# A change to a kernel

A Trainium2 kernel in raw Bass. Each change is traced through the code before it is run; then its result is given, and at the end why.

## The inputs

From the reference program:

~~~python
D_MODEL = 2048
BATCH = 1
SEQ = 256
DEPTH = 1
N_META = 16
CHUNK = 64
MIX_WIDTH = D_MODEL
GLA_WIDTH = MIX_WIDTH // 2
POOL_WIDTH = MIX_WIDTH - GLA_WIDTH
GLA_HEADS = 4
GLA_DV = GLA_WIDTH // GLA_HEADS
GLA_DK = GLA_DV // 2
GLA_KW = GLA_HEADS * GLA_DK
GATE_RANK = 16
GATE_TAU = 16.0
POOL_WINDOWS = (2, 4, 8, 16)
POOL_GROUPS = len(POOL_WINDOWS)
POOL_GC = POOL_WIDTH // POOL_GROUPS
D_FF = 4 * D_MODEL
EPS = 1e-6
SPLIT_POINTS = (
    GLA_KW,
    2 * GLA_KW,
    2 * GLA_KW + GLA_WIDTH,
    2 * GLA_KW + 2 * GLA_WIDTH,
    2 * GLA_KW + 2 * GLA_WIDTH + GATE_RANK,
)
D_IN = 2 * GLA_KW + 2 * GLA_WIDTH + GATE_RANK + POOL_WIDTH
HEAD_DIM = 128
N_HEADS_DSA = 8
N_HEADS_MOBA = 8
KV_LATENT = 256
IDX_HEADS = 16
IDX_DIM = 64
DSA_TOPK_MAX = 256
MOBA_BLOCK = 256
MOBA_TOPK_MAX = 3
N_MEM = 256
N_HEADS_MEM = 4
D_FF_2 = -(-8 * D_MODEL // (3 * 256)) * 256
ATTN_Q_BLOCK = 128
MOBA_Q_BLOCK = 64
DSA_WIDTH = N_HEADS_DSA * HEAD_DIM
MEM_WIDTH = N_HEADS_MEM * HEAD_DIM
def setup_inputs(seed=0):
    out = dict(first_inputs(seed))
    for name, value in second_inputs(seed + 1).items():
        if name != "x":
            out[name + "_2"] = value
    return out
def setup_inputs(seed=0):
    import zlib
    import numpy as np
    out = dict(_drawn_inputs(seed))
    spreads = {}
    factors = {'norm1_w': 2.793,
     'gate_b': 3.238,
     'gla_norm_w': 6.375,
     'norm2_w': 3.283,
     'b_gate_2': 8.0,
     'kv_norm_g_2': 8.0,
     'idx_k_norm_g_2': 8.0,
     'idx_k_norm_b_2': 8.0}
    for name, (base, spread) in spreads.items():
        noise = np.random.default_rng([zlib.crc32(name.encode()), seed]).standard_normal(out[name].shape)
        drawn = base * np.exp(spread * noise) if base else spread * noise
        out[name] = __import__('jax').numpy.asarray(drawn.astype(out[name].dtype))
    for name, factor in factors.items():
        out[name] = (out[name] * factor).astype(out[name].dtype)
    return out
~~~

## The kernel

This version passes the check below. Parts that the changes do not touch are left out, as marked.

~~~python
from contextlib import ExitStack
import concourse.bass as bass
from concourse import mybir
F32 = mybir.dt.float32
F32R = mybir.dt.float32r
ACT = mybir.ActivationFunctionType
ALU = mybir.AluOpType
AX = mybir.AxisListType
P = 128
D = 2048
DC = D // P
SEQ = 256
# ... lines 13 to 27 left out
IDX_H, IDX_D = 16, 64
# ... lines 29 to 39 left out
SEEN = (slice(0, P), slice(P, P + SEQ))
# ... lines 41 to 51 left out
B_WI = B_KI + IDX_D
# ... lines 53 to 101 left out
        at = [("dsa_o", beat - 2)]
    else:
        at = [("dsa_s", beat), ("dsa_t", beat - 1)]
    return [(name, j) for name, j in at if 0 <= j < H_DSA]
def moba_beat(beat, slot):
    at = [("moba_s", beat), ("moba_t", beat - 1)] if slot == 0 else [("moba_o", beat - 1)]
# ... lines 108 to 111 left out
def program(nc, A, out):
    ph, steps = plan()
    with ExitStack() as ctx:
# ... lines 115 to 121 left out
        def sem(name):
            return ctx.enter_context(nc.semaphore(name))
# ... lines 124 to 126 left out
        w_hi = sb("w_hi", [P, CUT, PIECE], F32R)
        w_lo = sb("w_lo", [P, CUT, PIECE], F32R)
        x_rows = sb("xa", [P, EVEN + DC * PAIR], F32R)
        xa = x_rows[:, EVEN:].rearrange("p (c n) -> p c n", c=DC)[:, :, 0:2 * LOW_AT].rearrange("p c (a n) -> p c a n", a=2)[:, :, :, 0:TOK]
        x_even = x_rows[:, EVEN:EVEN + DC * 2 * SEQ].rearrange("p (c a n) -> p c a n", c=DC, a=2)
        x_held = x_rows[:, HELD:HELD + DC * 2 * SEQ].rearrange("p (c a n) -> p c a n", c=DC, a=2)
        ht = sb("ht", [P, 2, D])
        k_mem = sb("k_mem", [P, H_MEM, SEQ])
        v_mem = sb("v_mem", [P, 2, H_MEM * P])
        ident = sb("ident", [P, P])
        ones = sb("ones", [P, P])
        vec = sb("vec", [P, 194])
        ut = sb("ut", [P, 2, SEQ])
        rt = sb("rt", [P, 2, SEQ])
        mean = sb("mean", [P, TOK])
        rsb = sb("rsb", [P, 2, SEQ])
        rstd = sb("rstd", [P, TOK])
        rows = sb("rows", [P, 2, P])
        small = sb("small", [P, 32])
        sb("edge", [P, 8])
        xb = over("xb", [P, FF_CH, 2, SEQ])
        def even_rows(name, n):
            v = over(name, [P, EDGE + n * 2 * SEQ])
            return v[:, EDGE:].rearrange("p (c a n) -> p c a n", c=n, a=2)
        xk = even_rows("xk", DC)
        xh = even_rows("xh", DC)
        xm = even_rows("xm", DC)
        xf = even_rows("xf", FF_CH)
        xd = over("xd", [P, DC, 2, 264])
        pad = nc.sbuf_tensor("pad", [P, 16384], F32R)
        pad.__enter__()
        xo = over("xo", [P, 8, 2, SEQ])
        pad.__exit__(None, None, None)
        pad = nc.sbuf_tensor("pad_rows", [P, 18432], F32R)
        pad.__enter__()
        row_w = over("row_w", [P, D])
        pad.__exit__(None, None, None)
        pad = nc.sbuf_tensor("pad_toks", [P, 16128], F32R)
        pad.__enter__()
        row_x = over("row_x", [P, SEQ])
        pad.__exit__(None, None, None)
        R = sb("region", [P, 20480])
        def reg(off, *shape, parts=P):
            size = 1
            for s in shape:
                size *= s
            v = R[0:parts, off:off + size]
            if len(shape) == 2:
                v = v.rearrange("p (a b) -> p a b", a=shape[0])
            if len(shape) == 3:
                v = v.rearrange("p (a b c) -> p a b c", a=shape[0], b=shape[1])
            return v
        ps = ctx.enter_context(nc.psum_tensor("ps", [P, 8, 512], F32))
        meta_tok = reg(8224, D, parts=META)
        mem_tok = reg(12288, 2, D)
        x_norm = reg(16384, 2, D)
        meta_sq = mem_tok[0:META, 0]
        gs, gt = reg(0, GLA_H, TOK), reg(1088, GLA_H, TOK)
        e_pos, e_neg, e_end = reg(2176, GLA_H, TOK), reg(3264, GLA_H, TOK), reg(4352, GLA_H, TOK)
        q_dec, k_inv, k_end = reg(5440, GLA_H, TOK), reg(6528, GLA_H, TOK), reg(7616, GLA_H, TOK)
        vT = reg(8704, 8, TOK)
        r_silu = reg(15104, 8, SEQ)
        pu = reg(12928, 8, TOK)
        S = reg(15104, GLA_H, NCH, GLA_DV)
        reset = reg(15104, GLA_H, TOK)
        v_meta = reg(19200, 1024, parts=META)
        ke_meta = rt[0:META].rearrange("p a b -> p (a b)")
        glr = mean[0:GATE_RANK]
        gw2 = ut[0:GATE_RANK].rearrange("p a b -> p (a b)")
        v_tok = reg(0, 2, 1024)
        ke_tok = reg(3264, 2, 512)
        sc = reg(4352, 2, GLA_H, P)
        oT = reg(8704, 8, SEQ)
        o_sq = reg(15104, 8, SEQ)
        o_ss = reg(17152, GLA_H, SEQ)
        o_rs = reg(18176, GLA_H, SEQ)
        win_a, win_b = reg(0, 2, TOK), reg(544, 2, TOK)
        pool_y = reg(2048, 8, SEQ)
        pool_w = reg(10880, 8, 256)
        qd, qi = reg(0, 8, SEQ), reg(2048, 8, SEQ)
# ... lines 207 to 213 stand in the diff
        uk_t, kh = reg(6144, H_DSA, 256), reg(10528, H_DSA, SEQ)
        vh = reg(14624, H_DSA * P), reg(19456, H_DSA * P)
        hb = reg(15648, TRI)
        sb_s = reg(16384, 2, 512)
        sb_pt = reg(17408, 2, 512)
        dist, distc = reg(18432, TRI), reg(18944, TRI)
        qm = reg(2048, 8, SEQ)
        km = reg(4096, 8, SEQ)
        vmo = reg(6144, 2, 1024)
        gates = reg(8192, DC, 2, SEQ)
        wfin = reg(0, D)
        m2 = reg(2048, 2, SEQ)
        lng, ln_rows = reg(12032, D), reg(14080, D)
        qx = reg(10880, H_MEM, SEQ)
        O_MEM = 17
        sq8 = st[:, 0:8].rearrange("p (a b) -> p a b", a=2)
        bn = st[:, 0:48].rearrange("p (a b c) -> p a b c", a=2, b=4)
        mv = st[:, 48:52].rearrange("p (a b) -> p a b", a=2)
        sd, rs, nm, r2 = st[:, 52:54], st[:, 54:56], st[:, 56:58], st[:, 58:60]
        n1s = st[:, 60:63]
        w_low, x_low = st[:, 72:73], st[:, 73:74]
        of_mean = {l: st[:, 74 + 2 * (l == 2):75 + 2 * (l == 2)] for l in range(3)}
        of_one = {l: st[:, 75 + 2 * (l == 2):76 + 2 * (l == 2)] for l in range(3)}
        rsa = st[:, 78:80]
        gb = st[:, 64:72].rearrange("p (a b) -> p a b", a=4)
        dg = ut[:].rearrange("p a (b n) -> p (a b) n", b=2)
        loaded = [sem(f"loaded{i}") for i in range(RAW)]
        hi_made, lo_made = sem("hi_made"), sem("lo_made")
        piece_done = sem("piece_done")
        bank_free = [sem(f"bank_free{i}") for i in range(BANKS)]
        step_done = sem("step_done")
        side_free = [sem(f"side_free{i}") for i in range(BANKS)]
        rows_in = sem("rows_in")
        consts = sem("consts")
        first_in = sem("first_in")
        mem_in = [sem(f"mem_in{s}") for s in range(4)]
        x_in, meta_in, gw_in = sem("x_in"), sem("meta_in"), sem("gw_in")
        memhi = sem("memhi")
        sums = sem("sums")
        squares = sem("squares")
        root = sem("root")
        normed = sem("normed")
        turned_hi = sem("turned_hi")
        diag, spread = sem("diag"), sem("spread")
        lng_hi, lng_lo = sem("lng_hi"), sem("lng_lo")
        wfin_in, ln_in = sem("wfin_in"), sem("ln_in")
        row_consts, rows_zero = sem("row_consts"), sem("rows_zero")
        row_w_hi, row_w_made = sem("row_w_hi"), sem("row_w_made")
        row_x_raw, row_x_hi, row_x_made = sem("row_x_raw"), sem("row_x_hi"), sem("row_x_made")
        gained, h_scaled = sem("gained"), sem("h_scaled")
        mem_inv = sem("mem_inv")
        half_done, end_cols = sem("half_done"), sem("end_cols")
        act_half, side_copied, up_squared = sem("act_half"), sem("side_copied"), sem("up_squared")
        re_sum, re_scaled, re_line, re_hi, re_lo, ff_half = sem("re_sum"), sem("re_scaled"), sem("re_line"), sem("re_hi"), sem("re_lo"), sem("ff_half")
        xb_hi, xb_lo = sem("xb_hi"), sem("xb_lo")
        pool_hi = sem("pool_hi")
        oa_hi, oa_lo = sem("oa_hi"), sem("oa_lo")
        merged, merged_hi, merged_lo = sem("merged"), sem("merged_hi"), sem("merged_lo")
        q_lined, qx_made = sem("q_lined"), sem("qx_made")
        g_lined, u_lined, silu_made, ff_made = sem("g_lined"), sem("u_lined"), sem("silu_made"), sem("ff_made")
        gate_z, gate_g, gate_e = sem("gate_z"), sem("gate_g"), sem("gate_e")
        gla_hi, gla_lo = sem("gla_hi"), sem("gla_lo")
        gate_made = sem("gate_made")
        kcentered = sem("kcentered")
        sc_zero, sc_masked = sem("sc_zero"), sem("sc_masked")
        pool_in, uk_in, pool_ready = sem("pool_in"), sem("uk_in"), sem("pool_ready")
        idx_acc = sem("idx_acc")
        kdup_ready, kdup_in = sem("kdup_ready"), sem("kdup_in")
        score_ready, score_cut, sel_ready, sel_cut = sem("score_ready"), sem("score_cut"), sem("sel_ready"), sem("sel_cut")
        dist_ready = sem("dist_ready")
        smax, sexp, pnorm = sem("smax"), sem("sexp"), sem("pnorm")
        out_done = sem("out_done")
        act_chain, dve_chain, pool_chain = sem("act_chain"), sem("dve_chain"), sem("pool_chain")
        ONE_TILE = [ph["glr"].b0, ph["glr"].b0 + 1, ph["dsa"].b0 + 2, ph["dsa"].b0 + 3]
        block = ctx.enter_context(nc.Block())
        SUMS = {"n1": 0, "on": 1, "nf": 2, "ckv": 3, "l0": 4, "l1": 5, "l2": 6}
        SQS = {"n1": 0, "on": 3, "n2": 4, "nf": 12, "ckv": 20, "kvar": 21}
        ROOTS = {name: n for n, name in enumerate(("n1", "on", "nf", "ckv", "kvar", "l0", "l1", "l2"))}
        DIAG = {"nf": 0, "l0": 1, "l1": 2, "l2": 3}
        HALVES = {"r": 0, "ffn": 8}
        TURNED = {"xT": 0, "n2T": 16, "nfT": 24, "l0T": 32, "l1T": 40}
        XB = {"mlp": 0, "ffn": 64}
        NORMED = {"n1": 0, "ckv": 6}
        HEADS = {"dsa": 0, "moba": H_DSA, "mem": H_DSA + H_MOBA}
        TURN_W = {"n2T": V_N2, "nfT": V_FIN, "l0T": V_LG, "l1T": V_LG + 16}
        TURN_TO = {"n2T": x_even, "nfT": x_even, "l0T": xd, "l1T": xa}
        def step_bank(key):
            n = steps[key]
            return ps[:, BANKS + n % BANKS, :]
        def tile_ps(ts, n):
            return ps[:, ts % BANKS, 0:n]
        def wait_tile_taken(eng, ts, td=0):
            eng.wait_ge(bank_free[ts % BANKS], td + (ts // BANKS + 1))
        def wait_tiles_taken(eng, end):
            for t in range(end - BANKS, end):
                wait_tile_taken(eng, t)
        def wait_step_taken(eng, key):
            n = steps[key]
            eng.wait_ge(side_free[n % BANKS], n // BANKS + 1)
        def taken(ins, key):
            ins.then_inc(side_free[steps[key] % BANKS], 1)
        def bank_for_step(eng, key):
            n = steps[key] - BANKS
            if n >= 0:
                eng.wait_ge(side_free[n % BANKS], n // BANKS + 1)
        def cols(g):
            return slice(512 * g, 512 * g + 512)
        def ln_cols(l):
            return vec[:, V_LG:V_LG + 96].rearrange("p (k l c) -> p l c k", k=2, l=3)[:, l]
        @block.sync
        def _(sp):
            mem_v, x_v = A["mem_2"][0].rearrange("(b p) n -> p b n", p=P), A["x"][0].rearrange("(b p) n -> p b n", p=P)
            def mem_part(s):
                sp.dma_start(mem_tok[:, :, 512 * s:512 * s + 512], mem_v[:, :, 512 * s:512 * s + 512]).then_inc(mem_in[s], 16)
            def load(bs, bd, srcs):
                if not (isinstance(bd, int) and bs + bd < RAW):
                    sp.wait_ge(lo_made, bd * 2 + (2 * (bs - RAW) + 2))
                for dst, src in srcs:
                    sp.dma_start(dst, src).then_inc(loaded[bs % RAW], 32 // len(srcs))
            def chunked(w):
                return w.rearrange("(c p) n -> p c n", p=P)
            def narrow(bs):
                return raw[:, bs % RAW].rearrange("p (c n) -> p c n", c=8)
            def broad(bs):
                return raw[:, bs % RAW].rearrange("p (c n) -> p c n", c=4)
            def pairs(b0, w, col, n_pairs):
                v = chunked(w)
                if n_pairs == 1:
                    for kb in range(2):
                        load(b0 + kb, 0, [(narrow(b0 + kb), v[:, 8 * kb:8 * kb + 8, col:col + 256])])
                    return
                with sp.Fori(0, n_pairs // 2) as i:
                    for q in range(2):
                        for kb in range(2):
                            bs = b0 + 2 * q + kb
                            load(bs, i * 4, [(narrow(bs), v[:, 8 * kb:8 * kb + 8, bass.ds(i * 512 + (col + q * 256), 256)])])
            def single(b0, w, col):
                for kb in range(2):
                    load(b0 + kb, 0, [(raw[:, (b0 + kb) % RAW, 0:PIECE].rearrange("p (c n) -> p c n", c=8),
                                       chunked(w)[:, 8 * kb:8 * kb + 8, col:col + P])])
            def groups(b0, w, col, n_groups, fours=FOURS):
                v = chunked(w)
                n = len(fours)
                for g in range(n_groups):
                    for k, c in enumerate(fours):
                        bs = b0 + n * g + k
                        load(bs, 0, [(broad(bs), v[:, c[0]:c[0] + 4, col + 512 * g:col + 512 * g + 512])])
            kvv = chunked(A["w_kv_mem_2"][0])
            b = ph["kvk"].b0
            for k, before in enumerate(((0,), (2,), (3,), ())):
# ... lines 364 to 417 left out
            wfi, wfo = chunked(A["w_ffn_in_2"][0]), chunked(A["w_ffn_out_2"][0])
            with sp.Fori(0, FF_GROUPS) as g:
                with sp.Fori(0, 11) as i:
                    for q in range(2):
                        for kb in range(2):
                            bs = ph["ffn"].b0 + 2 * q + kb
                            load(bs, g * 68 + i * 4,
                                 [(narrow(bs)[:, :, u * P:u * P + P],
                                   wfi[:, 8 * kb:8 * kb + 8, bass.ds(g * FF_CH * P + i * 256 + (u * D_FF2 + q * P), P)])
                                  for u in range(2)])
                with sp.Fori(0, 2) as i:
                    for q in range(2):
                        for k, c in enumerate(FF_FOURS):
                            bs = ph["ffn"].b0 + 44 + 6 * q + k
                            load(bs, g * 68 + i * 12, [(broad(bs)[:, 0:len(c)], wfo[:, bass.ds(g * FF_CH + c[0], len(c)),
                                                                                   bass.ds(i * 1024 + q * 512, 512)])])
            o_v = out[0].rearrange("(b p) n -> p b n", p=P)
            for tb in range(2):
                for g in range(4):
                    if tb == 0:
                        wait_step_taken(sp, ("l2o", g))
                    else:
                        wait_tile_taken(sp, ph["end"].t0 + g)
                    sp.dma_start(o_v[:, tb, cols(g)], ht[:, tb, cols(g)]).then_inc(out_done, 16)
            sp.wait_ge(out_done, 8 * 16)
        @block.gpsimd
        def _(pool):
            chain = [0]
            def link(ins):
                chain[0] += 1
                ins.then_inc(pool_chain, 1)
                pool.wait_ge(pool_chain, chain[0])
            link(nc.gpsimd.memset(ident[:], 0.0))
            nc.gpsimd.affine_select(out=ident[:], in_=ident[:], compare_op=ALU.not_equal, fill=1.0, base=0,
                                    pattern=[[-1, P]], channel_multiplier=1).then_inc(consts, 1)
            nc.gpsimd.memset(ones[:], 1.0).then_inc(consts, 1)
            nc.gpsimd.memset(st[:], 1.0).then_inc(consts, 1)
            link(nc.gpsimd.memset(rows[:], 0.0))
            n_rows = 0
            for t, r0, src in (
                (0, V_N1, A["norm1_w"][0]), (0, V_N2, A["norm2_w"][0]), (0, V_FIN, A["final_norm_w"]),
                (0, V_GB, A["gate_b"][0]), (0, V_GLA, A["gla_norm_w"][0]), (0, V_PS, A["pool_scale"][0]),
                (0, V_KVN, A["kv_norm_g_2"][0]),
                (0, V_BG, A["b_gate_2"][0].rearrange("a n -> (a n)")),
                (1, V_LG - 96, A["ln_g_2"][0].rearrange("a n -> (a n)")),
                (1, V_LB - 96, A["ln_b_2"][0].rearrange("a n -> (a n)")),
            ):
                n = src.shape[0] // P
                pool.dma_start(rows[r0:r0 + n, t, :], src.rearrange("(c p) -> c p", p=P)).then_inc(rows_in, 16)
                n_rows += 1
            for r0, src in ((V_IG - 96, A["idx_k_norm_g_2"]), (V_IB - 96, A["idx_k_norm_b_2"])):
                pool.dma_start(rows[r0:r0 + 1, 1, 0:IDX_D], src).then_inc(rows_in, 16)
                n_rows += 1
            assert n_rows == 12
            pool.dma_start(meta_tok, A["meta_tokens"]).then_inc(meta_in, 16)
            pool.dma_start(gw2, A["gate_w2"][0]).then_inc(gw_in, 16)
            def before_token(dst, src, fill, tb):
                return nc.gpsimd.affine_select(out=dst[:, SEEN[tb]], in_=src[:, SEEN[tb]], compare_op=ALU.is_ge, fill=fill, base=P * tb,
                                               pattern=[[-1, P * tb + P]], channel_multiplier=1)
            def rows_of(col, value, first, last):
                link(nc.gpsimd.memset(col, value))
                link(nc.gpsimd.affine_select(out=col, in_=col, compare_op=ALU.is_ge, fill=0.0, base=-first, pattern=[[0, 1]], channel_multiplier=1))
                link(nc.gpsimd.affine_select(out=col, in_=col, compare_op=ALU.is_ge, fill=0.0, base=last, pattern=[[0, 1]], channel_multiplier=-1))
            for col, at in ((w_low, (1, 4)), (x_low, (2, 5))):
                link(nc.gpsimd.memset(col, 0.0))
                for n in at:
                    link(nc.gpsimd.affine_select(out=col, in_=col, compare_op=ALU.not_equal, fill=-1.0, base=-n, pattern=[[0, 1]],
                                                 channel_multiplier=1))
            for l, scale in ((0, ALPHA), (2, 1.0)):
                rows_of(of_mean[l], scale, 0, 2)
                rows_of(of_one[l], scale, 3, 5)
            nc.gpsimd.memset(small[:, 12:13], 0.0).then_inc(row_consts, 1)
            wait_step_taken(pool, ("keT", 2))
            pool.dma_start(pool_w, A["pool_w"][0].rearrange("g (c p) d -> p (g c) d", p=P)).then_inc(pool_in, 16)
            nc.gpsimd.memset(R[:, 4352:4352 + 1024], 0.0).then_inc(sc_zero, 1)
            for tb in range(2):
                wait_step_taken(pool, ("sc", tb))
                nc.gpsimd.affine_select(out=sc[:, tb], in_=sc[:, tb], compare_op=ALU.is_ge, fill=0.0, base=0,
                                        pattern=[[0, GLA_H], [1, P]], channel_multiplier=-1).then_inc(sc_masked, 1)
            wait_step_taken(pool, ("nfT", 7))
# ... lines 498 to 509 stand in the diff
            pool.wait_ge(sel_ready, 1)
            for tb in range(2):
                before_token(mbias, mbias, NEG, tb).then_inc(sel_cut, 1)
            pool.wait_ge(oa_lo, 4)
            pool.dma_start(wfin, A["final_norm_w"].partition_broadcast(P)).then_inc(wfin_in, 16)
            pool.wait_ge(merged_lo, DC)
            nc.gpsimd.memset(ln_rows, 0.0).then_inc(rows_zero, 1)
            pool.wait_ge(rows_zero, 1)
            for l in range(3):
                g_row, b_row = A["ln_g_2"][0][l], A["ln_b_2"][0][l]
                if l > 0:
                    pool.wait_ge(gained, 8 * l)
                    pool.wait_ge(row_w_made, l)
                pool.dma_start(lng, g_row.partition_broadcast(P)).then_inc(ln_in, 16)
                pool.dma_start(ln_rows[0:3], g_row.partition_broadcast(3)).then_inc(ln_in, 16)
                pool.dma_start(ln_rows[3:6], b_row.partition_broadcast(3)).then_inc(ln_in, 16)
        @block.tensor
        def _(pe):
            side = [None]
            def slot():
                if side[0] is not None:
                    next(side[0], None)
            def finish():
                for _ in side[0]:
                    pass
                side[0] = None
            def done(ins):
                ins.then_inc(step_done, 1)
            def open_tile(t, td):
                if not (isinstance(td, int) and t + td < BANKS):
                    pe.wait_ge(bank_free[t % BANKS], td + t // BANKS)
            def pair(bs, bd, ts, td, rhs, n, blocks=EIGHTS, ready=None, one=False, between=None, wide=False):
                for bi, chunks in enumerate(blocks):
                    for half in range(2):
                        p = 2 * (bs + bi) + half
                        opens, closes = bi + half == 0, bi == len(blocks) - 1 and half == 1
                        pe.wait_ge(lo_made, bd * 2 + (p + 1))
                        for u in range(1 if one else 2):
                            if opens:
                                open_tile(ts + u, td)
                            if opens and u == 1 and between is not None:
                                between()
                            o = tile_ps(ts + u, 2 * SEQ if wide else n)
                            for ci, c in enumerate(chunks[4 * half:4 * half + 4]):
                                if ready is not None and u == 0:
                                    ready(c)
                                w = slice(P * ci, P * ci + P) if one else slice(256 * ci + P * u, 256 * ci + P * u + P)
                                hi, lo = w_hi[:, p % CUT, w], w_lo[:, p % CUT, w]
                                x = rhs(c)
                                x_hi, x_lo = x[:, 0], x[:, 1]
                                if wide:
                                    nc.tensor.matmul(o, hi, x.rearrange("p a n -> p (a n)"), start=opens and ci == 0, stop=False)
                                    ins = nc.tensor.matmul(o[:, 0:SEQ], lo, x_hi, start=False, stop=closes and ci == 3)
                                    continue
                                nc.tensor.matmul(o, hi, x_hi, start=opens and ci == 0, stop=False)
                                nc.tensor.matmul(o, hi, x_lo, start=False, stop=False)
                                ins = nc.tensor.matmul(o, lo, x_hi, start=False, stop=closes and ci == 3)
                        ins.then_inc(piece_done, 1)
                        slot()
            def row_product(o, tb, g, stop):
                return nc.tensor.matmul(o, row_x[:, P * tb:P * tb + P], row_w[:, cols(g)], start=True, stop=stop)
            def rows_ready(l):
                pe.wait_ge(row_x_made, l + 1)
                pe.wait_ge(row_w_made, l + 1)
            def broad_piece(p, pd, ts, td, lhs, chunks, opens, closes, ready=None, seed=None):
                pe.wait_ge(lo_made, pd + (p + 1))
                for tb in range(2):
                    if opens:
                        open_tile(ts + tb, td)
                    o = tile_ps(ts + tb, 512)
                    if opens and seed is not None:
                        row_product(o, tb, seed, False)
                    for ci, c in enumerate(chunks):
                        if ready is not None and tb == 0:
                            ready(c)
                        hi, lo = w_hi[:, p % CUT, 512 * ci:512 * ci + 512], w_lo[:, p % CUT, 512 * ci:512 * ci + 512]
                        x_hi, x_lo = lhs(c, tb)
                        nc.tensor.matmul(o, x_hi, hi, start=opens and ci == 0 and seed is None, stop=False)
                        nc.tensor.matmul(o, x_hi, lo, start=False, stop=False)
                        ins = nc.tensor.matmul(o, x_lo, hi, start=False, stop=closes and ci == len(chunks) - 1)
# ... lines 590 to 806 left out
                pe.wait_ge(pool_in, 16)
                for g in range(POOL_G):
                    for _ in range((2, 2, 5, 3)[g]):
                        yield
                    pe.wait_ge(pool_ready, g + 1)
                    for dt in range(2):
                        key = ("pool", 2 * g + dt)
                        bank_for_step(pe, key)
                        for c in range(2):
                            ins = nc.tensor.matmul(step_bank(key)[:, 0:SEQ], pool_w[:, 2 * g + c, dt * P:dt * P + P], pool_y[:, 2 * g + c],
                                                   start=c == 0, stop=c == 1)
                        done(ins)
            side[0] = pool_side()
            straight(ph["r"], 0, 4, from_tokens, SEQ)
            finish()
            def ready_mix(c):
                if c >= 8:
                    wait_step_taken(pe, ("pool", c - 8))
                elif c % 4 == 0:
                    pe.wait_ge(gla_lo, c // 4 + 1)
            side[0] = turns("n2T", ph["out"].t0)
            groups(ph["out"], held(xm), POOL_FIRST, ready_mix)
            finish()
            def last_turns(name, t0):
                turn(name, 6, t0)
                turn(name, 7, t0)
            def mlp_up(g, i):
                for q in range(2):
                    pair(f.b0 + 2 * q, g * 32 + i * 4, f.t0 + 2 * q, g * 6 + i, from_even, SEQ, wide=True)
            def mlp_down(g, i):
                def hidden(c):
                    pe.wait_ge(xb_lo, g * 16 + (XB["mlp"] + c + 1))
                for q in range(2):
                    group(f.b0 + 16 + 4 * q, g * 32 + i * 8, f.t0 + 16 + 2 * q, g * 6 + i, held(xh),
                          ready=hidden if isinstance(i, int) and i + q == 0 else None)
            def n2_side():
                last_turns("n2T", ph["out"].t0)
                yield
            f = ph["mlp"]
            side[0] = n2_side()
            straight(f, 0, 2, from_even, SEQ, ready=turned("n2T"), wide=True)
            finish()
            run(f, 2, 6, from_even, SEQ, wide=True)
            mlp_down(0, 0)
            mlp_down(0, 1)
            with pe.Fori(1, UP_GROUPS - 1) as g:
                with pe.Fori(0, 4) as i:
                    mlp_up(g, i)
                mlp_down(g, 0)
                mlp_down(g, 1)
            g = UP_GROUPS - 1
            with pe.Fori(0, 4) as i:
                mlp_up(g, i)
            nf_t0 = f.t0 + 24 * g + 16
            side[0] = turns("nfT", nf_t0)
            mlp_down(g, 0)
            mlp_down(g, 1)
            finish()
            def latent_side():
                last_turns("nfT", nf_t0)
                yield from slots(2)
                spread_step("nf", SEQ)
                yield from slots(6)
                ones_step(("ckv", 0), csq[:, 0], SUMS["ckv"])
                wait_tile_taken(pe, ph["dsa"].t0 + 2)
                key = ("wT", 0)
                bank_for_step(pe, key)
                for tb in range(2):
                    ins = nc.tensor.transpose(step_bank(key)[:, tb * IDX_H:(tb + 1) * IDX_H], ki[IDX_D:IDX_D + IDX_H, tb * P:tb * P + P],
                                              ident[IDX_D:IDX_D + IDX_H, IDX_D:IDX_D + IDX_H])
                done(ins)
                key = ("kmean", 0)
                bank_for_step(pe, key)
                done(nc.tensor.matmul(step_bank(key)[:, 0:SEQ], ones[0:IDX_D, :], ki[0:IDX_D], start=True, stop=True))
                for _ in range(4):
                    yield
                key = ("kvar", 0)
                bank_for_step(pe, key)
                pe.wait_ge(squares, SQS["kvar"] + 1)
                done(nc.tensor.matmul(step_bank(key)[:, 0:SEQ], ones[0:IDX_D, :], csq[0:IDX_D, 1], start=True, stop=True))
                yield
            def index_side():
                wait_tiles_taken(pe, ph["dsa"].t0 + 11)
                pe.wait_ge(kdup_in, 16)
# ... lines 891 to 900 stand in the diff
            f = ph["dsa"]
            straight(f, 0, 1, from_even, SEQ, ready=turned("nfT"))
            pair(f.b0 + 2, 0, f.t0 + 2, 0, from_even, SEQ, one=True)
            for q in range(4):
                pair(f.b0 + 4 + 2 * q, 0, f.t0 + 3 + 2 * q, 0, from_even, SEQ)
            finish()
            side[0] = index_side()
            for q in range(4, 8):
                pair(f.b0 + 4 + 2 * q, 0, f.t0 + 3 + 2 * q, 0, from_even, SEQ)
            finish()
            def transpose_seen(key, k):
                bank_for_step(pe, key)
                pe.wait_ge(pnorm, k + 1)
                for n in range(3):
                    ins = nc.tensor.transpose(step_bank(key)[:, n * P:n * P + P], sb_s[:, k % 2, n * P:n * P + P], ident[:])
                done(ins)
            def scores_seen(key, q, keys):
                bank_for_step(pe, key)
                for tb in range(2):
                    ins = nc.tensor.matmul(step_bank(key)[:, SEEN[tb]], q[:, tb * P:tb * P + P], keys[:, 0:P * tb + P], start=True, stop=True)
                done(ins)
            def out_seen(key, k, values):
                bank_for_step(pe, key)
                o, p = step_bank(key), sb_pt[:, k % 2]
                nc.tensor.matmul(o[:, 0:SEQ], values(0), p[:, 0:SEQ], start=True, stop=False)
                done(nc.tensor.matmul(o[:, P:SEQ], values(1), p[:, SEQ:TRI], start=False, stop=True))
            def transpose_p(key, k):
                bank_for_step(pe, key)
                pe.wait_ge(pnorm, k + 1)
                s = sb_s[:, k % 2].rearrange("p (b n) -> p b n", b=2)
                for kb in range(2):
                    for tb in range(2):
                        ins = nc.tensor.transpose(step_bank(key)[:, kb * SEQ + tb * P:kb * SEQ + tb * P + P], s[:, tb, kb * P:kb * P + P], ident[:])
                done(ins)
            def pt(k, kb):
                return sb_pt[:, k % 2, kb * SEQ:(kb + 1) * SEQ]
            def dsa_side():
                pe.wait_ge(uk_in, 32)
                for i in range(4):
                    key = ("ukT", i)
                    bank_for_step(pe, key)
                    for u in range(2):
                        for c in range(2):
                            ins = nc.tensor.transpose(step_bank(key)[:, u * 256 + c * P:u * 256 + c * P + P],
                                                      uk[:, 2 * i + u, c * P:c * P + P], ident[:])
                    done(ins)
                    if i % 2:
                        yield
                pe.wait_ge(normed, NORMED["ckv"] + 2)
                for i in range(4):
                    wait_step_taken(pe, ("ukT", i))
                for i in range(4):
                    key = ("kh", i)
                    bank_for_step(pe, key)
                    for u in range(2):
                        for c in range(2):
                            ins = nc.tensor.matmul(step_bank(key)[:, u * SEQ:(u + 1) * SEQ], uk_t[:, 2 * i + u, c * P:c * P + P], ckv[:, c],
                                                   start=c == 0, stop=c == 1)
                    done(ins)
                    yield
                uv4 = uv.rearrange("p (h c) d -> p c h d", c=2)
                for i in range(4):
                    key = ("vh", i)
                    kb, half = i // 2, i % 2
                    bank_for_step(pe, key)
                    for c in range(2):
                        ins = nc.tensor.matmul(step_bank(key).rearrange("p (h d) -> p h d", h=4), ckv[:, c, kb * P:kb * P + P],
                                               uv4[:, c, 4 * half:4 * half + 4], start=c == 0, stop=c == 1)
                    done(ins)
                    if i % 2:
                        yield
                wait_tiles_taken(pe, ph["moba"].t0)
                for i in range(4):
                    wait_step_taken(pe, ("kh", i))
                    wait_step_taken(pe, ("vh", i))
                for beat in range(H_DSA + 2):
                    for half in (0, 2):
                        for key in dsa_beat(beat, half):
                            name, j = key
                            k = HEADS["dsa"] + j
# ... lines 981 to 1167 left out
        def _(act):
            chain = [0]
            def link(ins):
                chain[0] += 1
                ins.then_inc(act_chain, 1)
                act.wait_ge(act_chain, chain[0])
# ... lines 1174 to 1441 left out
            def latent_side():
# ... lines 1443 to 1456 left out
                nc.scalar.activation(csq[0:IDX_D, 1], kdup[0:IDX_D], ACT.Square).then_inc(squares, 1)
                yield from slots(3)
                wait_step_taken(act, ("kvar", 0))
                norm_root("kvar", rstd[0:IDX_D, 0:SEQ])
# ... lines 1461 to 1482 left out
            def dsa_side():
# ... lines 1484 to 1495 left out
                for beat in range(H_DSA + 2):
                    if 0 <= beat - 1 < H_DSA:
                        exps(HEADS["dsa"] + beat - 1, sb_s[:, (beat - 1) % 2], SEEN)
# ... lines 1499 to 1515 left out
            def moba_side():
                yield from slots(2)
                for beat in range(H_MOBA + 1):
# ... lines 1519 to 1523 left out
                    if beat < H_MOBA:
                        k = HEADS["moba"] + beat
                        exps(k, sb_s[:, k % 2], SEEN)
# ... lines 1527 to 1693 left out
        def _(dve):
            chain = [0]
            def link(ins):
                chain[0] += 1
                ins.then_inc(dve_chain, 1)
                dve.wait_ge(dve_chain, chain[0])
# ... lines 1700 to 1780 left out
                take((name + "R", 0), lambda b: V.tensor_copy(rsb[:].rearrange("p a b -> p (a b)")[:, 0:n], b[:, 0:n]))
# ... lines 1782 to 1935 left out
                    take(("on", s), lambda b: V.tensor_scalar(R[:, 18176 + 512 * s:18176 + 512 * s + 512], b, 1.0 / GLA_DV, EPS, ALU.mult, ALU.add))
# ... lines 1937 to 2049 left out
            low = slice(0, IDX_D)
            def latent_side():
# ... lines 2052 to 2067 left out
                take(("wT", 0), lambda b: V.tensor_scalar(w_tok[:].rearrange("p a b -> p (a b)"), b[:, 0:2 * IDX_H],
                                                          IDX_D ** -0.5 * IDX_H ** -0.5, None, ALU.mult))
                take(("kmean", 0), lambda b: V.tensor_scalar(mean[low, 0:SEQ], b[low, 0:SEQ], 1.0 / IDX_D, None, ALU.mult))
                wait_step_taken(dve, ("kmean", 0))
                V.tensor_tensor(kdup[low], ki[low], mean[low, 0:SEQ], ALU.subtract).then_inc(kcentered, 1)
# ... lines 2073 to 2080 left out
                take(("kvar", 0), lambda b: V.tensor_scalar(rstd[low, 0:SEQ], b[low, 0:SEQ], 1.0 / IDX_D, LN_EPS, ALU.mult, ALU.add))
# ... lines 2082 to 2084 left out
                link(V.scalar_tensor_tensor(out=kdup[low], in0=kdup[low], scalar=vec[low, V_IG:V_IG + 1], in1=rstd[low, 0:SEQ],
                                            op0=ALU.mult, op1=ALU.mult))
                V.tensor_scalar(kdup[low], kdup[low], vec[low, V_IB:V_IB + 1], None, ALU.add).then_inc(kdup_ready, 1)
# ... lines 2088 to 2093 left out
            def dsa_tiles(b, j, n):
                def ev(ts, td):
                    complete()
                    for u in range(n):
                        k = j + u
                        dst = ckv[:, k] if k < 2 else ki if k < 3 else qi[:, k - 3] if k < 11 else qd[:, k - 11]
# ... lines 2100 to 2108 left out
            def index_side():
                for j in range(IDX_H):
# ... lines 2111 to 2115 left out
                    for tb in range(2):
                        wcol = w_tok[:, tb, j:j + 1]
                        if j == 0:
                            ins = V.tensor_scalar(score[:, SEEN[tb]], rr[:, SEEN[tb]], wcol, None, ALU.mult)
                        else:
                            ins = V.scalar_tensor_tensor(out=score[:, SEEN[tb]], in0=rr[:, SEEN[tb]], scalar=wcol, in1=score[:, SEEN[tb]],
# ... lines 2122 to 2129 left out
            def softmax_bias(key, k, bias, slope):
# ... lines 2131 to 2137 left out
                for tb in range(2):
                    ins = V.tensor_reduce(sm[:, tb:tb + 1], sb_s[:, k % 2, SEEN[tb]], AX.X, ALU.max, negate=True)
# ... lines 2140 to 2146 left out
            def softmax_norm(k):
# ... lines 2148 to 2150 left out
                for tb in range(2):
                    part = sb_s[:, k % 2, SEEN[tb]]
                    ins = V.tensor_scalar(part, part, sm[:, 6 + tb:7 + tb], None, ALU.mult)
                ins.then_inc(pnorm, 1)
            def dsa_side():
# ... lines 2156 to 2159 left out
                for rnd in range(TOPK // 8):
                    for tb in range(2):
                        ins = V.max(out=top8[:, tb], in_=score[:, SEEN[tb]])
                    link(ins)
                    for tb in range(2):
                        ins = V.match_replace(out=score[:, SEEN[tb]], in_to_replace=top8[:, tb], in_values=score[:, SEEN[tb]], imm_value=TAKEN)
# ... lines 2166 to 2490 left out
~~~

## The check

Each version is built for the chip and then run in the instruction-level simulator with its race detector on. The run must end, and the outputs must be finite and agree with the reference within bounds. A version can fail by a data race, a semaphore race, a deadlock, NaN or inf, wrong values, a read of memory that it has not written, or a refusal by the build. The simulator fills memory that was never written with NaN and refuses most reads of bytes that still belong to an earlier tile.

## Change 1, to the kernel above

~~~diff
--- before.py
+++ after.py
@@ -207,7 +207,8 @@
         sb_r = reg(4096, 2, 512)
         csq, ki = reg(5120, 2, SEQ), reg(5632, SEQ)
         ckv = reg(8192, 2, SEQ)
-        kdup = reg(8704, SEQ)
+        keys_even, keys_odd = reg(8704, SEQ), reg(5888, SEQ)
+        kdup = keys_even
         w_tok = reg(8960, 2, IDX_H)
         score, mbias = reg(8992, TRI), reg(9504, TRI)
         uk, uv = reg(10528, H_DSA, 256), reg(12576, 2 * H_DSA, P)
@@ -498,12 +499,14 @@
             for tb in range(2):
                 link(nc.gpsimd.iota(dist[:, SEEN[tb]], pattern=[[1, P * tb + P]], base=-P * tb, channel_multiplier=-1,
                                     allow_small_or_imprecise_dtypes=True))
+            link(nc.gpsimd.memset(keys_even[IDX_D:P], 0.0))
+            link(nc.gpsimd.memset(keys_odd[0:IDX_D], 0.0))
             for tb in range(2):
                 before_token(distc, dist, -1e32, tb).then_inc(dist_ready, 1)
             pool.dma_start(uk, A["w_uk_2"][0].rearrange("h p c -> p h c")).then_inc(uk_in, 16)
             pool.dma_start(uv, A["w_uv_2"][0].rearrange("h (c p) d -> p (h c) d", p=P)).then_inc(uk_in, 16)
             pool.wait_ge(kdup_ready, 1)
-            pool.dma_start(kdup[IDX_D:P], kdup[0:IDX_D]).then_inc(kdup_in, 16)
+            pool.dma_start(keys_odd[IDX_D:P], keys_even[0:IDX_D]).then_inc(kdup_in, 16)
             pool.wait_ge(score_ready, 1)
             for tb in range(2):
                 before_token(score, score, LOW, tb).then_inc(score_cut, 1)
@@ -891,10 +894,10 @@
                 for j in range(IDX_H):
                     key = ("idx", j)
                     bank_for_step(pe, key)
-                    r = IDX_D * (j % 2)
+                    keys = (keys_even, keys_odd)[j % 2]
                     for tb in range(2):
-                        ins = nc.tensor.matmul(step_bank(key)[:, SEEN[tb]], qi[r:r + IDX_D, j // 2, tb * P:tb * P + P],
-                                               kdup[r:r + IDX_D, 0:P * tb + P], start=True, stop=True)
+                        ins = nc.tensor.matmul(step_bank(key)[:, SEEN[tb]], qi[:, j // 2, tb * P:tb * P + P],
+                                               keys[:, 0:P * tb + P], start=True, stop=True)
                     done(ins)
                     yield
             side[0] = latent_side()
~~~

### Trace

1. The diff, hunk by hunk.
   - Views: `keys_even` is `reg(8704, SEQ)`, `keys_odd` is `reg(5888, SEQ)`, and `kdup` becomes a name for `keys_even`.
   - Pool: two linked memsets are added before the `distc` selects, on `keys_even[64:128]` and `keys_odd[0:64]`. The copy under `kdup_in` now goes to `keys_odd[64:128]`.
   - PE `index_side`: each idx matmul contracts 128 rows instead of 64, choosing one of the two key buffers by `j % 2`.

2. Layout around the new view, in fp32 columns of `R`. `sb_r` is 4096..5120, `csq` 5120..5632, `ki` 5632..5888, `keys_odd` 5888..6144, and `uk_t` starts at 6144. On the other side, `ckv` is 8192..8704, `keys_even` 8704..8960, `w_tok` 8960..8992, and `score` starts at 8992. The new buffer fills the gap between `ki` and `uk_t` exactly. It consumes no new SBUF, because `R` already has 20480 columns.

3. Older tenants of 5888..6144 and of 8704..8960. `q_dec` (5440..6528) and `e_end` (4352..5440) are GLA views; of these only `q_dec` covers 5888..6144. `vT` and `oT` start at 8704. Could a Pool memset overtake a reader of these? The memsets stand after `wait_step_taken(pool, ("nfT", 7))`. PE issues turn 7 of nfT in `last_turns("nfT", nf_t0)`, after the r, out and mlp phases. The mix is consumed through `gla_lo` and PE products before that. The Trainium skill (TensorE: Matmul & The Clock Gate) states that matmuls start and complete in program order, so the GLA products that read `q_dec` are finished when the nfT step has completed. Whether an unseen line of the mlp evacuation uses these columns cannot be read here. The printed mlp operands are `x_even` and `xh`; `x_even` is not in `R`.

4. Later tenants. `km = reg(4096, 8, SEQ)` covers 4096..6144, so its chunk 7 is exactly `keys_odd`. Can a moba evacuation write it while an idx matmul still reads? `finish()` after the second `straight`-like loop of dsa pairs drains `index_side`, so all 16 idx steps are issued before any moba pair. An evacuation of a moba tile must follow its `piece_done`, raised by a later matmul on PE. In-order completion puts every idx read before it. `gates` at 8192 and `uk_t` at 6144 do not add a conflict: `gates` comes later still, and `uk_t` is disjoint from both.

5. Memsets among their Pool neighbours. Each goes through `link`, which increments `pool_chain` and waits for `chain[0]`, so each has completed before Pool continues. The Python counter advances by one per call, and the wait values follow. The preceding iota is linked too. Both memsets write fp32 SBUF starting at partition 64 or 0 over 64 partitions, as GpSimd may. `distc` reads only `dist`. The waits depend only on Pool itself, so no cycle arises.

6. DVE and ACT beside the memset. Do any of their writes meet partitions 64..127 of `keys_even`? The printed writes are `kdup[low]` with `low = slice(0, IDX_D)`: the subtraction, the product, the bias add. ACT reads `kdup[0:IDX_D]`. The Pool memset touches 64..127 only, disjoint. `ki` is written over 256 columns ending at 5888, beside the `keys_odd` memset but not inside it.

7. The copy. `pool.wait_ge(kdup_ready, 1)` precedes it; that increment rides on the last DVE write, and the product before it is linked. Source is partitions 0..63 of `keys_even`, destination 64..127 of `keys_odd`; both are [64, 256] with dim 0 as partition. The DMA raises `kdup_in` to 16. It is the sole printed increment, and `pe.wait_ge(kdup_in, 16)` takes the full count, which the Trainium skill (DMA: Bandwidth & Descriptors) gives as the mark that all data landed.

8. Does PE see the memsets as finished? The chain is: memsets complete, Pool waits on `pool_chain`, Pool issues the DMA, the DMA increments `kdup_in`, PE waits. Both zero halves are therefore ordered before the first idx matmul. The lower half of `keys_even` is ordered the same way through `kdup_ready`. Every one of the 128 rows in both buffers has a writer:
   - `keys_even`: 0..63 DVE, 64..127 memset.
   - `keys_odd`: 0..63 memset, 64..127 DMA.

9. Arithmetic by hand.
   - j=0: `qi[:, 0]` against `keys_even`. Rows 0..63 hold head 0 times the keys, and rows 64..127 hold head 1 times zero. The sum is head 0.
   - j=1: `qi[:, 0]` against `keys_odd`. Rows 0..63 multiply zero, and rows 64..127 multiply the copied keys. The sum is head 1.
   - j=7: `qi[:, 3]`, odd, head 7.
   - j=15: `qi[:, 7]` with `keys_odd`, head 15.
   
   A zero row harms only if `qi` is NaN or inf. `wait_tiles_taken(pe, ph["dsa"].t0 + 11)` covers tiles 0..10 of dsa: two `ckv`, one `ki`, eight `qi`. All of `qi` is written, with finite projections, before the first trip.

10. Shapes and PSUM. For tb=0 the stationary is [128,128], the moving [128,128], output columns 0..128; for tb=1 the moving is [128,256], output 128..384. Both fit one 512-column bank. Each output is one matmul with `start=True, stop=True`, so a cleared bit of its neighbour loses nothing. Row tiling disappears: all matmuls now use the full array, so two row tiles cannot write one bank together. Step counts, `bank_for_step` and `done` are unchanged. Both operands remain fp32 views of `R`.

11. Other readers of the old duplicate. Did anything need keys at `kdup[64:128]`, which is now zero? The printed uses are the DVE lines on `low`, the ACT square on 0..63, the copy source, and the idx matmul. `ones_step`, `kmean` and `kvar` read `csq` or `ki`. Nothing printed misses it.

12. Weighing. The riskiest new access is `keys_odd`, in its memset over old GLA columns and its overlap with `km`. The first is closed by the wait on `("nfT", 7)`, the second by PE's in-order completion and `finish()`. The zero halves reach PE through `link` and `kdup_in`. The residue is unseen users of columns 5888..6144. The forecast is a pass, with the index scores mathematically unchanged.

Verdict before the run: it passes the check (chance of passing: 91 in 100).

### Result

The version passed the check. It also gave the right result on a Trainium2 chip.

## Why change 1 passed

A near version failed with a data race:

~~~text
RaceCondition: Serialization hazard (Pool instruction with Q7 core 0 writing SBUF partitions 64-79 then Pool instruction with Q7 core 4 writing SBUF partitions 64-79): the earlier instruction is Pool instruction #50 and engine Pool is only synchronized with Pool instructions through #49 when the current instruction issues; two Q7 cores both reading, or both writing, the same 16 SBUF partitions at the same time can corrupt data and hang the Pool engine (seen on trn2 hardware). Make the Pool engine wait for the earlier instruction's completion before it issues the current one.
Earlier instruction:
[cut]
~~~

From that version to this one:

~~~diff
--- before.py
+++ after.py
@@ -280,5 +280,4 @@
         pool_in, uk_in, pool_ready = sem("pool_in"), sem("uk_in"), sem("pool_ready")
         idx_acc = sem("idx_acc")
-        keys_zero = sem("keys_zero")
         kdup_ready, kdup_in = sem("kdup_ready"), sem("kdup_in")
         score_ready, score_cut, sel_ready, sel_cut = sem("score_ready"), sem("score_cut"), sem("sel_ready"), sem("sel_cut")
@@ -501,6 +500,6 @@
                 link(nc.gpsimd.iota(dist[:, SEEN[tb]], pattern=[[1, P * tb + P]], base=-P * tb, channel_multiplier=-1,
                                     allow_small_or_imprecise_dtypes=True))
-            nc.gpsimd.memset(keys_even[IDX_D:P], 0.0).then_inc(keys_zero, 1)
-            nc.gpsimd.memset(keys_odd[0:IDX_D], 0.0).then_inc(keys_zero, 1)
+            link(nc.gpsimd.memset(keys_even[IDX_D:P], 0.0))
+            link(nc.gpsimd.memset(keys_odd[0:IDX_D], 0.0))
             for tb in range(2):
                 before_token(distc, dist, -1e32, tb).then_inc(dist_ready, 1)
@@ -892,5 +891,4 @@
             def index_side():
                 wait_tiles_taken(pe, ph["dsa"].t0 + 11)
-                pe.wait_ge(keys_zero, 2)
                 pe.wait_ge(kdup_in, 16)
                 for j in range(IDX_H):
~~~

The version holds most narrowly at `link(nc.gpsimd.memset(keys_even[IDX_D:P], 0.0))`. The operand starts at partition 64. Since Q7 cores are counted from the operand's start, core 0 writes partitions 64-79. The next Pool instructions are the `keys_odd[0:IDX_D]` memset, which starts at 0 and stays on cores 0 to 3, and the `distc` selects. Those selects span 128 partitions from 0, so core 4 writes 64-79. The bytes differ, but the 16 partitions are the same.

In the near version the memsets only did `.then_inc(keys_zero, 1)`, and Pool waited for neither. The message says exactly this: core 0 then core 4 on partitions 64-79, with Pool synchronized only through #49 when #50 is the earlier instruction. Only the `keys_even` memset fits the first half. The later instruction is likely the first `distc` select, as the text is cut.

The deciding rule comes from the message: Pool must wait for the earlier instruction's completion. The Trainium skill (GPSIMD Engine Reference) agrees that consecutive Pool instructions are no barrier between cores. `link` adds that wait on Pool: `pool.wait_ge(pool_chain, chain[0])`. It also places both zero halves before the copy whose `kdup_in` PE awaits.

The trace in hindsight. The forecast was right. Step 5 decided it: it read `link` as complete before Pool continues, which is the protection. It never asked which Q7 core serves which partitions, and step 12 ranked the riskiest access elsewhere, so the reason for that wait was missed.

Step 10 says "all matmuls now use the full array". That holds for the idx products but not for all: `kmean` and `kvar` still contract 64 rows through `ones[0:IDX_D, :]`, and the `wT` transposes read 16 rows from partition 64.

Steps 3, 4, 6 and 11 rested partly on left-out lines. For the check, the pass settles the doubt about unseen users of columns 5888..6144.

To carry over. When a change adds a Pool compute instruction whose operand starts at a partition other than 0, map Q7 cores from each operand's start and check that Pool waits for its completion before a Pool compute instruction puts a different core on the same 16 partitions, both reading or both writing, even when the bytes differ.
